# A change to a kernel

A Trainium2 kernel in Tile. Each change is traced through the code before it is run; then its result is given, and at the end why.

## The inputs

From the reference program:

~~~python
D_MODEL = 1024
BATCH = 1
SEQ = 1024
DEPTH = 1
DEC_BATCH = 8
DEC_SEQ = 4
PAST_LEN = 8192
PAGE_SIZE = 128
D_LRU = D_MODEL // 2
LRU_BLOCKS = 8
LRU_BW = D_LRU // LRU_BLOCKS
CONV_W = 4
LRU_C = 8.0
D_RWKV = D_MODEL - D_LRU
RWKV_HEAD = 64
RWKV_HEADS = D_RWKV // RWKV_HEAD
R_DECAY = 64
R_ICLR = 64
R_GATE = 128
D_MIX = D_LRU + D_RWKV
RWKV_PROJ_W = 3 * D_RWKV + R_DECAY + R_ICLR + R_GATE
IN_W = 2 * D_LRU + RWKV_PROJ_W
D_FF = 256 * ((8 * D_MODEL // 3 + 255) // 256)
N_MOD = 9
NORM_EPS = 1e-6
GN_EPS = 64e-5
L2_EPS = 1e-12
kernel_name = "hybrid_rglru_rwkv7_adaln_step"
~~~

The reference program's inputs, by name, type and shape:

~~~text
x_prompt: float32 [1, 1024, 1024]
x_sample: float32 [8, 4, 1024]
c_prompt: float32 [1, 1024]
c_sample: float32 [8, 1024]
state_lru_conv: float32 [1, 8, 3, 512]
state_lru_h: float32 [1, 8, 512]
state_rwkv_shift: float32 [1, 8, 1792]
state_rwkv_wkv: float32 [1, 8, 8, 64, 64]
w_ada: float32 [1, 1024, 9216]
b_ada: float32 [1, 9216]
ffn1_norm: float32 [1, 1024]
ffn1_w_gate: float32 [1, 1024, 2816]
ffn1_w_up: float32 [1, 1024, 2816]
ffn1_w_down: float32 [1, 2816, 1024]
mix_norm: float32 [1, 1024]
w_in: float32 [1, 1024, 2816]
w_out: float32 [1, 1024, 1024]
lru_conv_w: float32 [1, 4, 512]
lru_conv_b: float32 [1, 512]
lru_wx: float32 [1, 8, 64, 64]
lru_bx: float32 [1, 512]
lru_wa: float32 [1, 8, 64, 64]
lru_ba: float32 [1, 512]
lru_lambda: float32 [1, 512]
rwkv_mu: float32 [1, 1792]
rwkv_w0: float32 [1, 512]
rwkv_w2: float32 [1, 64, 512]
rwkv_a0: float32 [1, 512]
rwkv_a2: float32 [1, 64, 512]
rwkv_g2: float32 [1, 128, 512]
rwkv_k_k: float32 [1, 512]
rwkv_k_a: float32 [1, 512]
rwkv_r_k: float32 [1, 8, 64]
rwkv_ln_w: float32 [1, 512]
rwkv_ln_b: float32 [1, 512]
ffn2_norm: float32 [1, 1024]
ffn2_w_gate: float32 [1, 1024, 2816]
ffn2_w_up: float32 [1, 1024, 2816]
ffn2_w_down: float32 [1, 2816, 1024]
final_norm: float32 [1024]
~~~

## The kernel

This version passes the check below. Parts that the changes do not touch are left out, as marked.

~~~python
import numpy as np
from contextlib import ExitStack
import concourse.bass as bass
import concourse.tile as tile
from concourse import mybir
F32 = mybir.dt.float32
F32R = mybir.dt.float32r
AF = mybir.ActivationFunctionType
ALU = mybir.AluOpType
PSUM = bass.MemoryType.PSUM
D, NP, NB, TS = 1024, 1024, 8, 4
T = NP + NB * TS
KD = D // 128
DFF = 2816
NH = DFF // 128
CH = [(0, 384), (384, 384), (768, 288)]
PL = NP - 768
NORM_EPS = 1e-6
GROUPS = [(0, 3), (3, 4)] + [(g, g + 3) for g in range(4, 22, 3)]
DL = 0.6065306597126334
CL = 64
NC = NP // CL
GN_EPS = 64e-5
L2_EPS = 1e-12
V_N1, V_NM, V_N2, V_NF = 72, 80, 88, 96
V_CW, V_CB, V_BX, V_BA, V_LAM = 104, 120, 124, 128, 132
V_MU, V_W0, V_A0, V_KK, V_KA, V_RK, V_LNW, V_LNB = 136, 150, 154, 158, 162, 166, 170, 174
def trunk(tc, a):
    nc = tc.nc
    es = ExitStack()
    const = es.enter_context(tc.tile_pool(name="const", bufs=1, reuse_waits="tile"))
    PL_, m = {}, {}
    def split(raw, hi, lo):
        nc.scalar.activation(hi, raw, AF.Copy)
        nc.vector.tensor_tensor(lo, raw, hi.bitcast(F32), op=ALU.subtract)
    def weight(src):
        r = PL_["w"].tile([128, 1024], F32, "wr", "wr")
        nc.sync.dma_start(r if len(src.shape) == 2 else r.rearrange("p (k o) -> p k o", k=src.shape[1]), src)
        h = PL_["w"].tile([128, 1024], F32R, "wh", "wh")
        l = PL_["w"].tile([128, 1024], F32R, "wl", "wl")
        split(r, h, l)
        return h, l
    def mm3(ps, parts):
        n = len(parts)
        for i, (wh, wl, xh, xl) in enumerate(parts):
            nc.tensor.matmul(ps, wh, xl, start=(i == 0), stop=False)
            nc.tensor.matmul(ps, wl, xh, start=False, stop=False)
            nc.tensor.matmul(ps, wh, xh, start=False, stop=(i == n - 1))
    class Pool:
        def __init__(self, pool, bufs):
            self.pool, self.bufs = pool, bufs
        def tile(self, shape, dt, tag, name):
            return self.pool.tile(shape, dt, tag=tag, name=name, bufs=self.bufs[tag])
    def opened(ph, name, bufs, **kw):
        return Pool(ph.enter_context(tc.tile_pool(name=name, bufs=1, **kw, reuse_waits="tile")), bufs)
    P = opened(es, "ps", {"mm": 3, "q": 2, "wu": 2, "py": 1}, space=PSUM)
    fn = [0]
    def F(shape, name):
        fn[0] += 1
        return P.tile(shape, F32, tag=("mm", "q", "wu", "mm", "q", "wu", "mm")[fn[0] % 7], name=name)
    def MM(shape, name):
        return P.tile(shape, F32, tag="mm", name=name)
    def PY(shape, name):
        return P.tile(shape, F32, tag="py", name=name)
    vec = const.tile([128, 178], F32, name="vec")
    nc.sync.dma_start(vec, a["vec"])
    cT = const.tile([128, KD, 32], F32, name="cT")
    nc.vector.memset(cT, 0.0)
    ctr = const.tile([128, KD, 9], F32, name="ctr")
    nc.sync.dma_start(ctr, a["cT"])
    nc.scalar.activation(cT[:, :, 0:9], ctr, AF.Silu)
    ones = const.tile([128, 1], F32, name="ones")
    nc.vector.memset(ones, 1.0 / D)
    ident = const.tile([128, 128], F32, name="ident")
    from concourse.masks import make_identity
    make_identity(nc, ident)
    eps = const.tile([128, 1], F32, name="eps")
    nc.vector.memset(eps, NORM_EPS)
    hp = es.enter_context(tc.tile_pool(name="hp", bufs=1, reuse_waits="tile"))
    PL_["mc"] = es.enter_context(tc.tile_pool(name="mc", bufs=1, side="right", reuse_waits="tile"))
    mod = const.tile([128, 72, 9], F32, name="mod")
    E = const.tile([128, 9], F32, name="E")
# ... lines 83 to 85 left out
    def ada(b, ps_, sp):
        t0, st = (b, KD) if b < KD else (2 * b, 1)
        ps = ps_([128, 256], "adaps")
        for hf in range(2):
            w = PL_["w"].tile([128, 1024], F32, "wr", "wa").rearrange("p (q o) -> p q o", q=4)
# ... lines 91 to 96 left out
        r = sp.tile([128, 256], F32, tag="adar", name="adar")
# ... lines 98 to 104 left out
    def coeff(s, i, k, gcol):
        nc.vector.scalar_tensor_tensor(s[:, k, :], mod[:, 8 * i + k, :], 1.0,
                                       vec[:, gcol + k:gcol + k + 1].to_broadcast([128, 9]), op0=ALU.add, op1=ALU.mult)
    def rstd_of(ci, ps_, sp):
        c, n = CH[ci]
        b = n // 4
        acc = sp.tile([128, n], F32, tag="acc", name="nacc")
        for k in range(KD):
            if k == 0:
                nc.scalar.activation(acc, x[:, 0, c:c + n], AF.Square)
            else:
                sq = sp.tile([128, n], F32, tag="sq", name="nsq")
# ... lines 117 to 121 left out
        rn = sp.tile([128, 4], F32, tag="rn", name="rn")
# ... lines 123 to 127 left out
        rs = sp.tile([128, n], F32, tag="rs", name="nrs")
        nc.scalar.activation(rs, pb, AF.Copy)
        return rs
    def norm(k, ci, rs, sc, i_sh, h, sp):
        c, n = CH[ci]
        np_ = n if ci < 2 else PL
        t = sp.tile([128, n], F32, tag="t", name="nt")
        sh = mod[:, 8 * i_sh + k, :]
        nc.vector.scalar_tensor_tensor(t[:, 0:np_], x[:, k, c:c + np_], sc[:, k, 0:1], rs[:, 0:np_],
                                       op0=ALU.mult, op1=ALU.mult)
        hi, lo = h[ci][0][:, k, 0:np_], h[ci][1][:, k, 0:np_]
        nc.scalar.activation(hi, t[:, 0:np_], AF.Identity, bias=sh[:, 0:1])
        nc.vector.scalar_tensor_tensor(lo, t[:, 0:np_], sh[:, 0:1], hi.bitcast(F32), op0=ALU.add, op1=ALU.subtract)
    def norm_samples(rs, sc, i_sh, h, sp):
        t = sp.tile([128, KD, 32], F32, tag="t", name="nts")
        tk = t.rearrange("p k (b s) -> p k b s", b=NB)
        xs = x[:, :, NP:T]
        nc.vector.tensor_tensor(t, xs, rs[:, PL:PL + 32].unsqueeze(1).to_broadcast([128, KD, 32]), op=ALU.mult)
        nc.vector.tensor_tensor(tk, tk, sc[:, :, 1:9].unsqueeze(3).to_broadcast([128, KD, NB, TS]), op=ALU.mult)
        nc.vector.tensor_tensor(tk, tk, mod[:, 8 * i_sh:8 * i_sh + 8, 1:9].unsqueeze(3).to_broadcast([128, KD, NB, TS]), op=ALU.add)
        split(t, h[2][0][:, :, PL:PL + 32], h[2][1][:, :, PL:PL + 32])
    def acc_x(ps, ci, ob, g, gs):
        c, n = CH[ci]
        np_ = n if ci < 2 else PL
        nc.vector.scalar_tensor_tensor(x[:, ob, c:c + np_], ps[:, 0:np_], g[:, ob, 0:1], x[:, ob, c:c + np_],
                                       op0=ALU.mult, op1=ALU.add)
        if np_ < n:
            nc.vector.tensor_tensor(sacc[:, ob, :], ps[:, np_:n], sacc[:, ob, :], op=ALU.add)
    sacc = const.tile([128, KD, 32], F32, name="sacc")
    def add_samples(g):
        sv = sacc.rearrange("p k (b s) -> p k b s", b=NB)
        nc.vector.tensor_tensor(sv, sv, g[:, :, 1:9].unsqueeze(3).to_broadcast([128, KD, NB, TS]), op=ALU.mult)
        nc.vector.tensor_tensor(x[:, :, NP:T], x[:, :, NP:T], sacc, op=ALU.add)
    def ffn(pre, h, gc, sp, hid, done, bg=iter(())):
        nc.vector.memset(sacc, 0.0)
        for g0, g1 in GROUPS:
            ms = list(range(g0, g1))
            hid_t = []
            for m in ms:
# ... lines 167 to 170 left out
                fh = hid.tile([128, T], F32R, tag="fh", name="fh")
                fl = hid.tile([128, T], F32R, tag="fl", name="fl")
                hid_t.append((fh, fl))
                for ci, (c, n) in enumerate(CH):
# ... lines 175 to 179 left out
                    sg = sp.tile([128, n], F32, tag="t", name="sg")
                    nc.scalar.activation(sg, pg, AF.Silu)
                    hf = sp.tile([128, n], F32, tag="t", name="hf")
# ... lines 183 to 199 left out
    dram = es.enter_context(tc.tile_pool(name="dram", bufs=1, space=bass.MemoryType.DRAM))
    RW = 2304
    dC = [dram.tile([NP, RW], F32, name=f"dc{h}") for h in range(2)]
    MN = (256, 0)
    OV = (0, 2048)
    O2, OT, OG = 1024, 1536, 1792
    dKs = dram.tile([2, 2, 32, 2, 192], F32, name="dks")
    dM = dram.tile([4, NC, 128, 64], F32, name="dm")
    dGs = dram.tile([2, 2, 32, 2, 128], F32, name="dgs")
    dAs = dram.tile([128, 4, 2, 32], F32, name="das")
    dBV = dram.tile([2, 64, 2, 2, T], F32, name="dbv")
    dY = dram.tile([4, 128, T], F32, name="dy")
    dT1 = dram.tile([4, NC, 2, 32, 32], F32, name="dt1")
    def rows(h, off, n):
        return dC[h][:, off:off + n].rearrange("(c s) f -> s c f", s=CL)
    def smp(ap, w=TS):
        return ap.rearrange("p (b s) -> p b s", s=w)
    def chk(ap, w=CL):
        return ap.rearrange("p (c s) -> p c s", s=w)
    def mixer_consts():
        m = {}
        g2 = PL_['mc'].tile([128, 512], F32, name="g2w")
        nc.sync.dma_start(g2, a["g2"])
        m["g2"] = g2
        for n, sh in (("cmask", [128, 128]), ("smask", [32, 64]), ("bmask", [128, NB]), ("shiftT", [128, 14, NB]),
                      ("convT", [128, 4, NB, 3]), ("h0T", [128, 4, NB])):
            m[n] = PL_['mc'].tile(sh, F32, name=n)
            nc.sync.dma_start(m[n], a[n])
        bo = PL_['mc'].tile([128, 128], F32, name="bo")
# ... lines 229 to 232 left out
        hv = PL_['mc'].tile([128, 178], F32, name="hv")
        nc.vector.tensor_scalar(hv, vec, 0.5, None, op0=ALU.mult)
        m["hv"] = hv
        om = PL_['mc'].tile([128, 14], F32, name="om")
        nc.vector.tensor_scalar(om, vec[:, V_MU:V_MU + 14], -1.0, 1.0, op0=ALU.mult, op1=ALU.add)
        m["om"] = om
        oka = PL_['mc'].tile([128, 4], F32, name="oka")
        nc.vector.tensor_scalar(oka, hv[:, V_KA:V_KA + 4], -1.0, 1.0, op0=ALU.mult, op1=ALU.add)
        m["oka"] = oka
        m["shO"] = PL_['mc'].tile([128, 14, 9], F32, name="shO")
        m["cvO"] = PL_['mc'].tile([128, 4, 9, 3], F32, name="cvO")
        m["hO"] = PL_['mc'].tile([128, 4, 9], F32, name="hO")
        m["pc"] = PL_['mc'].tile([128, NC, 4], F32, name="pc")
        m["pcs"] = PL_['mc'].tile([128, 4, NB], F32, name="pcs")
        e2 = PL_['mc'].tile([128, 1], F32, name="gneps")
# ... lines 248 to 250 left out
        t = [PL_['mc'].tile([128, 4], F32, name=f"spt{i}") for i in range(5)]
# ... lines 252 to 264 left out
        m["sp4"] = PL_['mc'].tile([128, 4], F32, name="sp4")
        m["nsp8"] = PL_['mc'].tile([128, 4], F32, name="nsp8")
# ... lines 267 to 269 left out
        for n in ("lru_wx", "lru_wa"):
            w = PL_['mc'].tile([128, 4, 128], F32, name=n)
# ... lines 272 to 277 left out
    def proj(*tis):
        W = [weight(a["w_in"][ti]) for ti in tis]
        for ci, (c, n) in enumerate(CH):
            for j, w in enumerate(W):
                ps = MM([128, n], "pj") if len(W) == 1 else F([128, n], "pj")
                mm3(ps, [(w[0][:, 128 * k:128 * k + 128], w[1][:, 128 * k:128 * k + 128],
                          h2[ci][0][:, k], h2[ci][1][:, k]) for k in range(KD)])
                yield (ci, c, n, ps) if len(W) == 1 else (j, ci, c, n, ps)
    def evac_pad(R, pad, ps, ci, c, n):
        w = pad + TS
        o_ = pad + NP
        if ci < 2:
            nc.scalar.activation(R[:, pad + c:pad + c + n], ps, AF.Copy)
        else:
            nc.scalar.activation(R[:, pad + c:pad + NP], ps[:, 0:PL], AF.Copy)
            nc.scalar.activation(smp(R[:, o_:o_ + NB * w], w)[:, :, pad:w], smp(ps[:, PL:n]), AF.Copy)
    class Shifted:
        def __init__(self, mi):
            self.mi = mi
            self.xs = S("xs")
        def put(self, ci, c, n, ps):
# ... lines 299 to 306 left out
            if ci < 2:
                self.edge = PL_["sm_"].tile([128, 1], F32, tag="edge", name="edge", bufs=4)
# ... lines 309 to 315 left out
        def end(self):
            return self.xs
    def shifted(mi, wi):
        s = Shifted(mi)
        for p in proj(wi):
            s.put(*p)
        return s.end()
    qn = [0]
    def Q(shape, name):
        qn[0] += 1
        return P.tile(shape, F32, tag=("q", "wu")[qn[0] % 2], name=name)
    def gram(src, X, incl, swap):
        for c0 in range(0, NC, 8):
            pg = Q([128, 8, CL], "pgm")
            for c in range(8):
                t0 = CL * (c0 + c)
                for par in range(2):
                    v, o = slice(64 * par, 64 * par + 64), 64 * (par ^ swap)
                    nc.tensor.matmul(pg[o:o + 64, c], src[v, t0:t0 + CL], X[v, t0:t0 + CL], start=True, stop=True,
                                     tile_position=(64 * par, o))
            gm = PL_['sm_'].tile([128, 8, CL], F32, tag="gm", name="gm")
            nc.vector.tensor_tensor(gm, pg, m["cmask"][:, 64 * incl:64 * incl + 64].unsqueeze(1).to_broadcast([128, 8, CL]), op=ALU.mult)
            yield c0, gm
    def state_side(hp_, j, X):
        for h in range(2):
            nc.gpsimd.dma_start(rows(h, MN[h] + 128 * (4 * h + hp_) + 64 * j, CL), chk(X[64 * h:64 * h + 64, 0:NP]))
    def value_side(hp_, j, c0, gm):
        for h in range(2):
            nc.gpsimd.dma_start(rows(h, MN[h] + 128 * (4 * (1 - h) + hp_) + 64 * j, CL)[:, c0:c0 + 8], gm[64 * h:64 * h + 64])
    def prep_k(hp_, wa, k_=None):
# ... lines 346 to 348 left out
        for ci, (c, n) in enumerate(CH):
# ... lines 350 to 362 left out
        nc.vector.tensor_copy(m["pc"][:, :, hp_:hp_ + 1], Pp[:, :, CL:CL + 1])
# ... lines 364 to 366 left out
        st = Q([128, 9, 2], "st")
        rn = PL_['sm_'].tile([128, 9, 2], F32, tag="rn", name="rn")
# ... lines 369 to 387 left out
        A = S("A")
# ... lines 389 to 396 left out
        D_ = nc.gpsimd.dma_start
# ... lines 398 to 405 left out
    def grams_s(hp_, j, kt, bt, X):
        pg = [Q([32, 2, 32], "pgs") for par in range(2)]
        for kb, src in ((0, kt), (1, bt)):
            for par in range(2):
                v = slice(64 * par, 64 * par + 64)
                nc.tensor.matmul(pg[par][:, kb], src[v, NP:T], X[v, NP:T], start=True, stop=True, tile_position=(64 * par, 0))
        for par in range(2):
            gm = PL_['sm_'].tile([32, 2, 32], F32, tag="gms", name="gms")
            nc.vector.tensor_tensor(gm, pg[par], m["smask"][:, 32 * j:32 * j + 32].unsqueeze(1).to_broadcast([32, 2, 32]), op=ALU.mult)
            nc.gpsimd.dma_start(dGs[par, hp_ % 2, :, hp_ // 2].rearrange("s (k j t) -> s k j t", k=2, j=2)[:, :, j], gm)
    def prep_rv(hp_, kt, bt, Pp, Ps):
        col = lambda t, i: t[:, i + hp_:i + hp_ + 1]
        D_ = nc.gpsimd.dma_start
        r_ = shifted(hp_, 8 + hp_)
        nc.vector.tensor_tensor(chk(r_[:, 0:NP]), chk(r_[:, 0:NP]), Pp[:, :, 1:CL + 1], op=ALU.mult)
        nc.vector.tensor_tensor(smp(r_[:, NP:T]), smp(r_[:, NP:T]), Ps[:, :, 1:5], op=ALU.mult)
        state_side(hp_, 1, r_)
        D_(dAs[:, hp_, 1], r_[:, NP:T])
        bv = S("bv")
        nc.vector.tensor_tensor(bv, r_, kt, op=ALU.mult)
        rk = PL_['sm_'].tile([128, 128], F32, tag="rk", name="rk")
        nc.vector.tensor_scalar(rk, m["bo"], col(vec, V_RK), None, op0=ALU.mult)
        for c0, gm in gram(kt, r_, 1, 1):
            value_side(hp_, 1, c0, gm)
        for c0, gm in gram(bt, r_, 1, 0):
            for h in range(2):
                D_(rows(h, MN[h] + OG + 64 * hp_, CL)[:, c0:c0 + 8], gm[64 * h:64 * h + 64])
        grams_s(hp_, 1, kt, bt, r_)
        v_ = shifted(8 + hp_, 16 + hp_)
        for ci, (c, n) in enumerate(CH):
            ps = Q([128, n], "pbo")
            nc.tensor.matmul(ps, rk, bv[:, c:c + n], start=True, stop=True)
            nc.vector.tensor_tensor(bv[:, c:c + n], ps, v_[:, c:c + n], op=ALU.mult)
        for par in range(2):
            D_(dBV[hp_ % 2, :, hp_ // 2, par], bv[64 * par:64 * par + 64])
        for s in range(9):
            n = 128 if s < 8 else 32
            pt = Q([128, 3, 128], "ptr")
            for j, src in enumerate((kt, bt, v_)):
                nc.tensor.transpose(pt[0:n, j, :], src[:, 128 * s:128 * s + n], ident)
            if s % 2 == 0:
                kb = PL_['sm_'].tile([128, 2, 2, 3, 64], F32, tag="kbv", name="kbv", bufs=3)
            nc.scalar.activation(kb[0:n, s % 2].rearrange("p a j v -> p j a v"), pt[0:n].rearrange("p j (a v) -> p j a v", a=2), AF.Copy)
            if s == 8:
                nc.scalar.dma_start(dKs[:, hp_ % 2, :, hp_ // 2].rearrange("a t f -> t a f"), kb[0:32, 0].rearrange("p a j v -> p a (j v)"))
            elif s % 2:
                for par in range(2):
                    o2 = O2 + 64 * (4 * par + hp_)
                    for j, h, off in ((0, 1 - par, MN[1 - par] + o2), (1, par, MN[par] + o2), (2, 1 - par, OV[1 - par] + 64 * hp_)):
                        nc.scalar.dma_start(dC[h][128 * (s - 1):128 * (s + 1), off:off + 64].rearrange("(b r) f -> r b f", r=128), kb[:, :, par, j])
    def trow(par, g, s0, t0):
        off = MN[par] + OT + 64 * g + t0
        return dC[par][:, off:off + 32].rearrange("(c s) t -> c s t", s=CL)[:, s0:s0 + 32]
    def inverse(b):
        D_ = nc.gpsimd.dma_start
        M = PL_["iv"].tile([128, 32, 32], F32, tag="iM", name="iM")
        Tt = PL_["iv"].tile([128, 1024], F32, tag="iT", name="iT")
        tmp = PL_["iv"].tile([128, 1024], F32, tag="iX", name="iX")
# ... lines 464 to 466 left out
        for q, par, h, r0 in parts:
# ... lines 468 to 476 left out
        for q, par, h, r0 in parts:
# ... lines 478 to 482 left out
    def last_on(*engines):
        tr = nc.cur_bb.bb.instructions
        return [next(i for i in reversed(tr) if i.engine == e.engine) for e in engines]
    def merge(b, M, tmp):
        D_ = nc.gpsimd.dma_start
        st = ExitStack()
        for i in last_on(nc.tensor, nc.scalar, nc.sync):
            st.enter_context(tc.issue_after(i))
        mb = dM[2 * b:2 * b + 2].rearrange("g c s t -> (g c) s t")
        gc = slice(2 * b, 2 * b + 2)
        MA = M
        TX = tmp.rearrange("p (n t) -> p n t", t=32)
        for par in range(2):
            r0 = 64 * par
            nc.sync.dma_start(MA[r0:r0 + 32], mb[:, r0:r0 + 32, 32:64].rearrange("n s t -> s n t"))
            nc.sync.dma_start(TX[r0:r0 + 32], dT1[gc, :, par].rearrange("g c s t -> s (g c) t"))
            for g in range(2):
                nc.sync.dma_start(TX[r0 + 32:r0 + 64, NC * g:NC * g + NC], trow(par, 2 * b + g, 32, 32).rearrange("c s t -> s c t"))
        for half in range(2):
            pa = P.tile([128, NC, 32], F32, tag="py", name="pa")
            for n in range(NC):
                for par in range(2):
                    r0 = 64 * par
                    nc.tensor.matmul(pa[r0 + 32:r0 + 64, n, :], MA[r0:r0 + 32, NC * half + n, :], TX[r0:r0 + 32, NC * half + n, :],
                                     start=True, stop=True, tile_position=(r0, r0 + 32))
            for par in range(2):
                r0 = 64 * par + 32
                nc.scalar.activation(MA[r0:r0 + 32, NC * half:NC * half + NC], pa[r0:r0 + 32], AF.Copy)
        for half in range(2):
            pa = P.tile([128, NC, 32], F32, tag="py", name="pa")
            for n in range(NC):
                for par in range(2):
                    r0 = 64 * par
                    nc.tensor.matmul(pa[r0:r0 + 32, n, :], MA[r0 + 32:r0 + 64, NC * half + n, :], TX[r0 + 32:r0 + 64, NC * half + n, :],
                                     start=True, stop=True, tile_position=(r0 + 32, r0))
            for par in range(2):
                r0 = 64 * par
                nc.scalar.activation(TX[r0:r0 + 32, NC * half:NC * half + NC], pa[r0:r0 + 32], AF.Copy)
                D_(trow(par, 2 * b + half, 0, 32).rearrange("c s t -> s c t"), TX[r0:r0 + 32, NC * half:NC * half + NC])
        st.close()
    QS = [(q, q // 2, q % 2, slice(32 * q, 32 * q + 32)) for q in range(4)]
    def vterm(ps, gm, kb, stop):
        for g2 in range(2):
            for q, par, g1, qs in QS:
                nc.tensor.matmul(ps[qs, g2, :], gm[qs, g2, 0:32], kb[qs, g2, 128:192], start=(g2 == 0), stop=stop and g2 == 1,
                                 tile_position=(32 * q, 32 * q))
    def mterm(ps, gm, U):
        for g2 in range(2):
            for q, par, g1, qs in QS:
                nc.tensor.matmul(ps[qs, g2, :], gm[qs, g2, 64:96], U[qs, g2, :], start=True, stop=True, tile_position=(32 * q, 32 * q))
    def yterm(ps, gm, kb, U, j, start, stop):
        for g2 in range(2):
            for q, par, g1, qs in QS:
                nc.tensor.matmul(ps[qs, g2, :], gm[qs, g2, 32 + 64 * j:64 + 64 * j], kb[qs, g2, 128:192] if j == 0 else U[qs, g2, :],
                                 start=start and g2 == 0, stop=stop and g2 == 1, tile_position=(32 * q, 32 * q))
    def pairs(f):
        for g in range(4):
            for par in range(2):
                f(g, par, slice(64 * par, 64 * par + 64), g == 0)
    def chain():
        mm = nc.tensor.matmul
        def load(c):
            ch = PL_['rg'].tile([128, 2560], F32, tag="ch", name="ch")
            X2 = PL_['rg'].tile([128, 8, 64], F32, tag="X2", name="X2")
            for h in range(2):
                r = slice(64 * h, 64 * h + 64)
                nc.sync.dma_start(ch[r, 256 * h:256 * h + RW], dC[h][CL * c:CL * c + CL])
                nc.sync.dma_start(X2[r, 4 - 4 * h:8 - 4 * h].rearrange("p g v -> p (g v)"), dC[h][CL * c:CL * c + CL, OV[h]:OV[h] + 256])
            x1 = lambda par: ch[:, 0:256].rearrange("p (g v) -> p g v", g=4) if par else ch[:, 2304:2560].rearrange("p (g v) -> p g v", g=4)
            v4 = lambda o, n: ch[:, 256 + o:256 + o + n].rearrange("p (g t) -> p g t", t=64)
            return x1, X2, ch[:, 256:1280].rearrange("p (h j t) -> p h j t", h=8, j=2), v4(O2, 512), v4(OT, 256), v4(OG, 256)
        nxt = load(0)
        for par in range(2):
            nc.vector.memset(nxt[0](par)[64 * par:64 * par + 64], 0.0)
        for c in range(NC):
            x1, X2, L1, L2, tt, g2_ = nxt
            nxt = load(c + 1) if c + 1 < NC else None
            pcb = m["pc"][:, c, :].unsqueeze(2).to_broadcast([128, 4, 64])
            Sd = PL_['stp'].tile([128, 4, 64], F32, tag="Sd", name="Sd")
            for par in range(2):
                v = slice(64 * par, 64 * par + 64)
                nc.vector.tensor_tensor(Sd[v], x1(par)[v], pcb[v], op=ALU.mult)
            pw = P.tile([128, 4, 64], F32, tag="wu", name="pw")
            pairs(lambda g, par, v, st: mm(pw[v, g], L1[:, 4 * par + g, 0], x1(par)[:, g], start=True, stop=True, tile_position=(0, 64 * par)))
            W = PL_['stp'].tile([128, 4, 64], F32, tag="W", name="W")
            nc.scalar.activation(W, pw, AF.Copy)
            pu = P.tile([128, 4, 64], F32, tag="wu", name="pu")
            pairs(lambda g, par, v, st: mm(pu[v, g], tt[v, g], W[v, g], start=True, stop=True, tile_position=(64 * par, 64 * par)))
            nc.scalar.activation(X2[0:64, 0:4], pu[0:64], AF.Copy)
            nc.vector.tensor_copy(X2[64:128, 4:8], pu[64:128])
            pd = P.tile([128, 4, 64], F32, tag="wu", name="pd")
            pairs(lambda g, par, v, st: mm(pd[v, g], L2[:, 4 * par + g], X2[:, 4 * par + g], start=True, stop=True, tile_position=(0, 64 * par)))
            t = PL_['stp'].tile([128, 4, 64], F32, tag="t", name="St")
            nc.vector.tensor_tensor(t, pd, pcb, op=ALU.mult)
            if nxt:
                for par in range(2):
                    v = slice(64 * par, 64 * par + 64)
                    nc.vector.tensor_tensor(nxt[0](par)[v], t[v], Sd[v], op=ALU.add)
            else:
                nc.vector.tensor_tensor(t, t, Sd, op=ALU.add)
                nc.gpsimd.dma_start(a["p_wkv"], t)
            e = c % 2
            if e == 0:
                py = P.tile([128, 2, 4, 64], F32, tag="py", name="py")
            pairs(lambda g, par, v, st: mm(py[v, e, g], L1[:, 4 * par + g, 1], x1(par)[:, g], start=st and e == 0, stop=False, tile_position=(0, 64 * par)))
            pairs(lambda g, par, v, st: mm(py[v, e, g], g2_[v, g], X2[v, 4 * par + g], start=False, stop=(g == 3 and e == 1),
                                           tile_position=(64 * par, 64 * par)))
            if e:
                post(py.rearrange("p c a v -> p (c a) v"), CL * (c - 1))
    def group_norm(py, nh, o):
        tl = lambda n, sh: o(sh, F32, n)
        mu = tl("gmu", [128, nh])
        nc.vector.tensor_reduce(mu.unsqueeze(2), py, axis=mybir.AxisListType.X, op=ALU.add)
        nc.vector.tensor_scalar(mu, mu, 1.0 / 64, None, op0=ALU.mult)
        yc = tl("yc", [128, nh, 64])
        nc.vector.tensor_tensor(yc, py, mu.unsqueeze(2).to_broadcast([128, nh, 64]), op=ALU.subtract)
        sq = tl("ysq", [128, nh, 64])
        nc.scalar.activation(sq, yc, AF.Square)
        va = tl("gva", [128, nh])
        nc.vector.tensor_reduce(va.unsqueeze(2), sq, axis=mybir.AxisListType.X, op=ALU.add)
        nc.scalar.activation(va, va, AF.Sqrt, scale=1.0 / 64, bias=m["gneps"])
        nc.vector.reciprocal(va, va)
        nc.vector.tensor_tensor(yc, yc, va.unsqueeze(2).to_broadcast([128, nh, 64]), op=ALU.mult)
        return yc
    def gated(t0, w, src, o, tag):
        bv = o([128, 4, w], F32, "bvl")
        nc.gpsimd.dma_start(bv, dBV.rearrange("g v p a t -> (g v) (p a) t")[:, :, t0:t0 + w])
        o1 = o([128, 4, w], F32, "o1")
        for j in range(4):
# ... lines 612 to 615 left out
        pg = P.tile([128, 4, w], F32, tag=tag, name="pgt")
        for j in range(4):
            nc.tensor.matmul(pg[:, j], m["g2"][:, 128 * j:128 * j + 128], m["sgd"][:, t0:t0 + w], start=True, stop=True)
        for j in range(4):
            nc.vector.scalar_tensor_tensor(o1[:, j], o1[:, j], vec[:, V_LNB + j:V_LNB + j + 1], pg[:, j], op0=ALU.add, op1=ALU.mult)
        return o1
    def post(py, t0):
        o = lambda sh, dt, n: PL_["gn_"].tile(sh, dt, tag=n, name=n)
        yc = group_norm(py, 8, o)
        pt = P.tile([128, 2, 2, 2, CL], F32, tag="q", name="ptY")
        for c in range(2):
            for p in range(2):
                nc.tensor.transpose(pt[:, c, p].rearrange("p a t -> p (a t)"), yc[:, 4 * c + 2 * p:4 * c + 2 * p + 2].rearrange("p a b -> p (a b)"), ident)
        o1 = gated(t0, 2 * CL, lambda j: pt[:, :, j // 2, j % 2, :], o, "q")
        ci = t0 // 384
        hi, lo = m["y"][ci]
        c = t0 - CH[ci][0]
        split(o1, hi[:, 4:8, c:c + 2 * CL], lo[:, 4:8, c:c + 2 * CL])
    def post_s(py, o):
        yc = group_norm(py, 2, o)
        pt = P.tile([128, 128], F32, tag="mm", name="ptS")
        nc.tensor.transpose(pt, yc[:, 0:2].rearrange("p a b -> p (a b)"), ident)
        ys = o([128, 128], F32, "ys")
        nc.scalar.activation(ys, pt, AF.Copy)
        y2 = o([128, 4, 32], F32, "y2")
        for g2 in range(2):
            for g1 in range(2):
                for par in range(2):
                    q = 32 * (2 * par + g1)
                    nc.gpsimd.dma_start(y2[64 * g1:64 * g1 + 64, 2 * g2 + par], ys[64 * g2:64 * g2 + 64, q:q + 32])
        return gated(NP, 32, lambda j: y2[:, j].unsqueeze(1), o, "mm")
    def sample_rwkv():
        late = PL_["mc"].tile([128, 4, 32], F32, name="late")
        pa, pb = S("spa"), S("spb")
        lay = {"ar": (pa, 0, 256), "kb": (pa, 256, 384), "gm": (pa, 640, 256), "y2": (pa, 896, 128),
               "W0": (pb, 0, 128), "W1": (pb, 128, 128), "U0": (pb, 256, 128), "U1": (pb, 384, 128), "yc": (pb, 512, 128),
               "ysq": (pb, 640, 128), "bvl": (pb, 640, 128), "ys": (pb, 768, 128), "x2": (pb, 896, 64), "gmu": (pb, 960, 2), "gva": (pb, 962, 2)}
        def o(sh, dt, n):
            if n == "o1":
                return late
            t, c0, w = lay[n]
            r = t[:, c0:c0 + w]
            if len(sh) == 3:
                r = r.rearrange("p (a b) -> p a b", a=sh[1])
            if len(sh) == 4:
                r = r.rearrange("p (a b c) -> p a b c", a=sh[1], b=sh[2])
            return r
# ... lines 663 to 670 left out
        def from_state(j, ps_small):
            out = o([128, 2, 64], F32, f"W{j}")
            nc.vector.tensor_copy(out, ps_small)
            for g2 in range(2):
                ps = P.tile([128, NB, 64], F32, tag="mm", name="psS")
# ... lines 676 to 686 left out
        pw = P.tile([128, 2, 64], F32, tag="mm", name="pws")
        vterm(pw, gm, kb, True)
        W = from_state(0, pw)
        U = W
        for i in range(TS - 1):
            pu = P.tile([128, 2, 64], F32, tag="mm", name="pus")
            mterm(pu, gm, U)
            U = o([128, 2, 64], F32, f"U{i % 2}")
            nc.vector.tensor_tensor(U, pu, W, op=ALU.add)
        py = P.tile([128, 2, 64], F32, tag="mm", name="pys")
# ... lines 697 to 699 left out
        for g2 in range(2):
# ... lines 701 to 704 left out
            for l in range(2):
                g = 2 * g2 + l
                ps = P.tile([128, NB, 64], F32, tag="mm", name="psN")
# ... lines 708 to 717 left out
    def lru(f):
        col = lambda i: vec[:, i + f:i + f + 1]
        R = LR("R", 3 + NP + 56)
        Rs = smp(R[:, 3 + NP:3 + NP + 56], 7)
        nc.vector.memset(R[:, 0:3], 0.0)
        nc.vector.tensor_copy(Rs[:, :, 0:3], m["convT"][:, f])
        for ci, c, n, ps in proj(f):
            evac_pad(R, 3, ps, ci, c, n)
        nc.vector.tensor_copy(m["cvO"][:, f, 0, :], R[:, NP:NP + 3])
        nc.vector.tensor_copy(m["cvO"][:, f, 1:9, :], Rs[:, :, 4:7])
        xc = LR("xc")
        for j in (3, 0, 1, 2):
            w = vec[:, V_CW + 4 * j + f:V_CW + 4 * j + f + 1]
            for out, src in ((xc[:, 0:NP], R[:, j:j + NP]), (smp(xc[:, NP:T]), Rs[:, :, j:j + 4])):
                if j == 3:
                    nc.scalar.activation(out, src, AF.Identity, scale=w, bias=col(V_CB))
                else:
                    nc.vector.scalar_tensor_tensor(out, src, w, out, op0=ALU.mult, op1=ALU.add)
        gx, ga = LR("gx"), LR("ga")
        for ci, (c, n) in enumerate(CH):
            for w, dst, vb in ((m["wg"][0], gx, V_BX), (m["wg"][1], ga, V_BA)):
                ps = P.tile([128, n], F32, tag="mm", name="pgl")
                nc.tensor.matmul(ps, w[:, f, :], xc[:, c:c + n], start=True, stop=True)
                nc.scalar.activation(dst[:, c:c + n], ps, AF.Sigmoid, bias=col(vb))
        nc.vector.tensor_tensor(gx, gx, xc, op=ALU.mult)
        th = xc
        nc.scalar.activation(th, ga, AF.Tanh, scale=m["sp4"][:, f:f + 1])
        nc.scalar.activation(ga, ga, AF.Exp, scale=m["nsp8"][:, f:f + 1])
        nc.scalar.activation(th, th, AF.Sqrt)
        nc.vector.scalar_tensor_tensor(th, ga, 1.0, th, op0=ALU.add, op1=ALU.mult)
        nc.vector.tensor_tensor(gx, gx, th, op=ALU.mult)
        a0, b0 = smp(ga[:, NP:T])[:, :, 0:1], smp(gx[:, NP:T])[:, :, 0:1]
        t = PL_['sm_'].tile([128, NB, 1], F32, tag="lt", name="lt")
        nc.vector.tensor_tensor(t, a0, m["h0T"][:, f].unsqueeze(2), op=ALU.mult)
        nc.vector.tensor_tensor(b0, b0, t, op=ALU.add)
        nc.vector.memset(a0, 0.0)
        h = gx
        nc.vector.tensor_tensor_scan(h, ga, gx, 0.0, ALU.mult, ALU.add)
        nc.vector.tensor_copy(m["hO"][:, f, 0:1], h[:, NP - 1:NP])
        nc.vector.tensor_copy(m["hO"][:, f, 1:9].unsqueeze(2), smp(h[:, NP:T])[:, :, 3:4])
        ge = LR("ge")
        for ci, c, n, ps in proj(4 + f):
            nc.scalar.activation(ge[:, c:c + n], ps, AF.Gelu_apprx_tanh)
        nc.vector.tensor_tensor(ge, h, ge, op=ALU.mult)
        nc.gpsimd.dma_start(dY[f], ge)
    def w_out(done):
        for half in range(2):
            W = []
            for og in range(2):
                W.append([weight(a["w_out"][4 * half + 2 * j:4 * half + 2 * j + 2, :, 512 * og:512 * og + 512].rearrange("k p o -> p k o")) for j in range(2)])
                for ci, og_ in [(ci, og) for ci in range(3)] if half == 0 else [] if og == 0 else [(ci, g) for ci in range(3) for g in range(2)]:
                    c, n = CH[ci]
                    for o in range(4):
                        ps = MM([128, n], "po")
                        w = [(W[og_][k // 2], slice(512 * (k % 2) + 128 * o, 512 * (k % 2) + 128 * o + 128)) for k in range(4)]
                        mm3(ps, [(w[k][0][0][:, w[k][1]], w[k][0][1][:, w[k][1]],
                                  m["y"][ci][0][:, 4 * half + k], m["y"][ci][1][:, 4 * half + k]) for k in range(4)])
                        acc_x(ps, ci, 4 * og_ + o, g2c, None)
                    if half == 1 and og_ == 1:
                        if ci == 2:
                            add_samples(g2c)
                        done(ci)
    def h_tile(nm, ci):
        return tuple(hp.tile([128, KD, CH[ci][1]], F32R, tag=f"h{ci}{p}", name=f"h{ci}{p}{nm}") for p in "hl")
    def h_tiles(nm):
        return [h_tile(nm, ci) for ci in range(3)]
    def normed(nm, ps_, sp, sc, i_sh):
        h = []
        def done(ci):
            r = rstd_of(ci, ps_, sp)
            h.append(h_tile(nm, ci))
            for k in range(KD):
                norm(k, ci, r, sc, i_sh, h, sp)
            if ci == 2:
                norm_samples(r, sc, i_sh, h, sp)
        return h, done
    xT = a["xT"].rearrange("(k p) t -> p k t", p=128)
    sc1 = const.tile([128, KD, 9], F32, name="sc1")
    sc2 = const.tile([128, KD, 9], F32, name="sc2")
    sc3 = const.tile([128, KD, 9], F32, name="sc3")
    g1c = const.tile([128, KD, 9], F32, name="g1c")
    g3c = const.tile([128, KD, 9], F32, name="g3c")
    g2c = mod[:, 40:48, :]
    dX = dram.tile([128, KD, T], F32, name="dx")
    def ffn_pools(ph):
        hid = ph.enter_context(tc.tile_pool(name="hid", bufs=3, side="right", reuse_waits="tile"))
        sp = opened(ph, "sp", {"t": 3, "sq": 2, "acc": 1, "rs": 2, "adar": 1, "rn": 2}, side="right")
        return hid, sp
    with ExitStack() as ph:
        xp = ph.enter_context(tc.tile_pool(name="xp", bufs=1, reuse_waits="tile"))
        x = xp.tile([128, KD, T], F32, tag="x", name="x")
# ... lines 809 to 811 left out
        for ci, (c, n) in enumerate(CH):
# ... lines 813 to 835 left out
        h2, norm2 = normed("2", PY, sp, sc2, 3)
        def done(ci):
            norm2(ci)
            c, n = CH[ci]
            nc.sync.dma_start(dX[:, :, c:c + n], x[:, :, c:c + n])
        ffn("ffn1", h1, g1c, sp, hid, done, bg=bg)
        for _ in bg:
            pass
    with ExitStack() as ph:
        PL_["w"] = opened(ph, "w1", {"wr": 2, "wh": 2, "wl": 2}, side="right")
        ml = ph.enter_context(tc.tile_pool(name="ml", bufs=1, side="right", reuse_waits="tile"))
        wa = ph.enter_context(tc.tile_pool(name="wap", bufs=1, reuse_waits="tile")).tile([128, T], F32, name="wa")
        lr = opened(ph, "lr", {"r": 4})
        PL_["iv"] = ph.enter_context(tc.tile_pool(name="iv", bufs=1, reuse_waits="tile"))
        sl = opened(ph, "sl", {"s": 4})
        ll = opened(ph, "ll", {"l": 6})
        PL_["sm_"] = ph.enter_context(tc.tile_pool(name="sm", bufs=2, reuse_waits="tile"))
        def S(name, n=T):
            return sl.tile([128, n], F32, "s", name)
        def Lg(name, n=T):
            return ll.tile([128, n], F32, "l", name)
        def LR(name, n=T):
            return lr.tile([128, n], F32, "r", name)
        m["w2"] = ml.tile([128, 512], F32, name="w2a2")
# ... lines 860 to 864 left out
        nc.scalar.activation(wa[0:64], xw[0:64], AF.Tanh)
        nc.scalar.activation(wa[64:128], xw[64:128], AF.Copy)
        rst = m["rst"] = ml.tile([128, T], mybir.dt.bfloat16, name="rst")
        nc.vector.memset(rst, 1.0)
        nc.vector.memset(rst[:, 0:NP:CL], 0.0)
        nc.vector.memset(rst[:, NP:T:TS], 0.0)
        kp = [prep_k(0, wa, first[1].end()), prep_k(1, wa)]
        z = PL_["sm_"].tile([128, 8, CL], F32, tag="gm", name="zt").rearrange("p a b -> p (a b)")[0:32].rearrange("p (c t) -> p c t", t=32)
        nc.vector.memset(z, 0.0)
        for g in range(4):
            for par in range(2):
                nc.gpsimd.dma_start(trow(par, g, 32, 0).rearrange("c s t -> s c t"), z)
        iv0 = inverse(0)
        lru(0)
# ... lines 879 to 886 left out
        sgd = PL_["mc"].tile([128, T], F32, tag="sgd", name="sgd")
# ... lines 888 to 893 left out
        merge(1, *iv1)
        lru(3)
        late = sample_rwkv()
    PL_["w"] = opened(es, "w2", {"wr": 2, "wh": 4, "wl": 4}, side="right")
    x = es.enter_context(tc.tile_pool(name="xp2", bufs=1, reuse_waits="tile")).tile([128, KD, T], F32, tag="x", name="x2")
    with ExitStack() as ph:
        PL_["rg"] = ph.enter_context(tc.tile_pool(name="rg", bufs=2, side="right", reuse_waits="tile"))
        PL_["stp"] = opened(ph, "stp", {"Sd": 1, "W": 2, "t": 1}, side="right")
        PL_["gn_"] = opened(ph, "gn", {"gmu": 2, "gva": 2, "yc": 1, "ysq": 1, "bvl": 1, "o1": 1}, side="right")
        m["y"] = h_tiles("y")
        nc.vector.memset(sacc, 0.0)
        for c, n in CH:
            nc.sync.dma_start(x[:, :, c:c + n], dX[:, :, c:c + n])
        for f in range(4):
            yr = PL_["w"].tile([128, T], F32, "wr", "yr")
            nc.sync.dma_start(yr, dY[f])
            for ci, (c, n) in enumerate(CH):
                split(yr[:, c:c + n], m["y"][ci][0][:, f], m["y"][ci][1][:, f])
        split(late, m["y"][2][0][:, 4:8, PL:PL + 32], m["y"][2][1][:, 4:8, PL:PL + 32])
        with tc.high_priority(3000):
            chain()
        sp = opened(ph, "sp2", {"t": 2, "sq": 2, "acc": 1, "rs": 1, "rn": 1}, side="right")
        h3, norm3 = normed("3", MM, sp, sc3, 6)
        w_out(norm3)
        nc.sync.dma_start(a["shO"], m["shO"])
        nc.sync.dma_start(a["cvO"], m["cvO"])
        nc.sync.dma_start(a["hO"], m["hO"])
    with ExitStack() as ph:
        hid, sp = ffn_pools(ph)
        yT = a["yT"].rearrange("(k p) t -> p k t", p=128)
        def final(ci):
            c, n = CH[ci]
            r = rstd_of(ci, PY, sp)
            yo = hp.tile([128, KD, n], F32, tag=f"h{ci}h", name="yo")
            for k in range(KD):
                nc.vector.scalar_tensor_tensor(yo[:, k], x[:, k, c:c + n], vec[:, V_NF + k:V_NF + k + 1], r, op0=ALU.mult, op1=ALU.mult)
                if k % 4 == 3:
                    nc.sync.dma_start(yT[:, k - 3:k + 1, c:c + n], yo[:, k - 3:k + 1])
        ffn("ffn2", h3, g3c, sp, hid, final)
    es.close()
def layout(i):
    f = lambda n: np.asarray(i[n])
    L = {}
    xt = np.concatenate([f("x_prompt").reshape(NP, D), f("x_sample").reshape(NB * TS, D)], 0)
# ... lines 938 to 940 left out
    w = f("w_ada")[0].reshape(2, 4, 128, 72, 128)
    order = [t for j in range(KD) for t in (j, KD + j)] + list(range(2 * KD, 72))
    L["w_ada"] = w[:, :, :, order].reshape(2, 4, 128, 36, 256).transpose(3, 0, 2, 1, 4)
    for p in ("ffn1", "ffn2"):
        for n in ("gate", "up"):
# ... lines 946 to 964 left out
    L["smask"] = (np.concatenate([t > p, t >= p], 1) & np.tile(p // TS == t // TS, (1, 2)))[0:32].astype(np.float32)
    L["bmask"] = (p // TS == np.arange(NB)[None, :]).astype(np.float32)
    return {k: np.ascontiguousarray(v) for k, v in L.items()}
_OUTS = {"yT": (D, T), "p_wkv": (128, 4, 64), "s_wkv": (128, 4, NB, 64), "shO": (128, 14, 9), "cvO": (128, 4, 9, 3), "hO": (128, 4, 9)}
def kernel(**inputs):
# ... lines 970 to 974 left out
    for n, v in arrays.items():
        a[n] = nc.dram_tensor(f"in_{n}", v.shape, mybir.dt.from_np(v.dtype), kind="ExternalInput").ap()
    for n, shape in _OUTS.items():
        a[n] = nc.dram_tensor(f"out_{n}", shape, F32, kind="ExternalOutput").ap()
# ... lines 979 to 983 left out
    sh, cv, ho = g("shO"), g("cvO"), g("hO")
    pw = g("p_wkv").reshape(2, 64, 4, 64).transpose(2, 0, 3, 1).reshape(1, 1, 8, 64, 64)
# ... lines 986 to 993 left out
~~~

## The check

Each version is built for the chip and then run in the instruction-level simulator with its race detector on. The run must end, and the outputs must be finite and agree with the reference within bounds. A version can fail by a data race, a semaphore race, a deadlock, NaN or inf, wrong values, a read of memory that it has not written, or a refusal by the build. The simulator fills memory that was never written with NaN and refuses most reads of bytes that still belong to an earlier tile. Tile gives a tile its slot at its first write; tiles of one tag take their slots in the order in which the code first writes them, while other ready work may be reordered; a deadlock over slots is found when the kernel is built.

## Change 1, to the kernel above

~~~diff
--- before.py
+++ after.py
@@ -1,5 +1,5 @@
 import numpy as np
-from contextlib import ExitStack
+from contextlib import ExitStack, contextmanager
 import concourse.bass as bass
 import concourse.tile as tile
 from concourse import mybir
@@ -551,44 +551,61 @@
             x1 = lambda par: ch[:, 0:256].rearrange("p (g v) -> p g v", g=4) if par else ch[:, 2304:2560].rearrange("p (g v) -> p g v", g=4)
             v4 = lambda o, n: ch[:, 256 + o:256 + o + n].rearrange("p (g t) -> p g t", t=64)
             return x1, X2, ch[:, 256:1280].rearrange("p (h j t) -> p h j t", h=8, j=2), v4(O2, 512), v4(OT, 256), v4(OG, 256)
+        fill = w_out()
+        need = lambda n: [next(fill, None) for _ in range(n)]
+        late = None
+        hot = lambda: tc.high_priority(3000)
         nxt = load(0)
         for par in range(2):
             nc.vector.memset(nxt[0](par)[64 * par:64 * par + 64], 0.0)
         for c in range(NC):
             x1, X2, L1, L2, tt, g2_ = nxt
-            nxt = load(c + 1) if c + 1 < NC else None
-            pcb = m["pc"][:, c, :].unsqueeze(2).to_broadcast([128, 4, 64])
-            Sd = PL_['stp'].tile([128, 4, 64], F32, tag="Sd", name="Sd")
-            for par in range(2):
-                v = slice(64 * par, 64 * par + 64)
-                nc.vector.tensor_tensor(Sd[v], x1(par)[v], pcb[v], op=ALU.mult)
-            pw = P.tile([128, 4, 64], F32, tag="wu", name="pw")
-            pairs(lambda g, par, v, st: mm(pw[v, g], L1[:, 4 * par + g, 0], x1(par)[:, g], start=True, stop=True, tile_position=(0, 64 * par)))
-            W = PL_['stp'].tile([128, 4, 64], F32, tag="W", name="W")
-            nc.scalar.activation(W, pw, AF.Copy)
-            pu = P.tile([128, 4, 64], F32, tag="wu", name="pu")
-            pairs(lambda g, par, v, st: mm(pu[v, g], tt[v, g], W[v, g], start=True, stop=True, tile_position=(64 * par, 64 * par)))
-            nc.scalar.activation(X2[0:64, 0:4], pu[0:64], AF.Copy)
-            nc.vector.tensor_copy(X2[64:128, 4:8], pu[64:128])
-            pd = P.tile([128, 4, 64], F32, tag="wu", name="pd")
-            pairs(lambda g, par, v, st: mm(pd[v, g], L2[:, 4 * par + g], X2[:, 4 * par + g], start=True, stop=True, tile_position=(0, 64 * par)))
-            t = PL_['stp'].tile([128, 4, 64], F32, tag="t", name="St")
-            nc.vector.tensor_tensor(t, pd, pcb, op=ALU.mult)
-            if nxt:
+            with hot():
+                nxt = load(c + 1) if c + 1 < NC else None
+                pcb = m["pc"][:, c, :].unsqueeze(2).to_broadcast([128, 4, 64])
+                Sd = PL_['stp'].tile([128, 4, 64], F32, tag="Sd", name="Sd")
                 for par in range(2):
                     v = slice(64 * par, 64 * par + 64)
-                    nc.vector.tensor_tensor(nxt[0](par)[v], t[v], Sd[v], op=ALU.add)
-            else:
-                nc.vector.tensor_tensor(t, t, Sd, op=ALU.add)
-                nc.gpsimd.dma_start(a["p_wkv"], t)
-            e = c % 2
-            if e == 0:
-                py = P.tile([128, 2, 4, 64], F32, tag="py", name="py")
-            pairs(lambda g, par, v, st: mm(py[v, e, g], L1[:, 4 * par + g, 1], x1(par)[:, g], start=st and e == 0, stop=False, tile_position=(0, 64 * par)))
-            pairs(lambda g, par, v, st: mm(py[v, e, g], g2_[v, g], X2[v, 4 * par + g], start=False, stop=(g == 3 and e == 1),
-                                           tile_position=(64 * par, 64 * par)))
-            if e:
-                post(py.rearrange("p c a v -> p (c a) v"), CL * (c - 1))
+                    nc.vector.tensor_tensor(Sd[v], x1(par)[v], pcb[v], op=ALU.mult)
+                pw = P.tile([128, 4, 64], F32, tag="wu", name="pw")
+                pairs(lambda g, par, v, st: mm(pw[v, g], L1[:, 4 * par + g, 0], x1(par)[:, g], start=True, stop=True, tile_position=(0, 64 * par)))
+                W = PL_['stp'].tile([128, 4, 64], F32, tag="W", name="W")
+                nc.scalar.activation(W, pw, AF.Copy)
+            need(1)
+            with hot():
+                pu = P.tile([128, 4, 64], F32, tag="wu", name="pu")
+                pairs(lambda g, par, v, st: mm(pu[v, g], tt[v, g], W[v, g], start=True, stop=True, tile_position=(64 * par, 64 * par)))
+                nc.scalar.activation(X2[0:64, 0:4], pu[0:64], AF.Copy)
+                nc.vector.tensor_copy(X2[64:128, 4:8], pu[64:128])
+            need(1)
+            if late:
+                with hot():
+                    post_b(*late)
+                late = None
+            with hot():
+                pd = P.tile([128, 4, 64], F32, tag="wu", name="pd")
+                pairs(lambda g, par, v, st: mm(pd[v, g], L2[:, 4 * par + g], X2[:, 4 * par + g], start=True, stop=True, tile_position=(0, 64 * par)))
+                t = PL_['stp'].tile([128, 4, 64], F32, tag="t", name="St")
+                nc.vector.tensor_tensor(t, pd, pcb, op=ALU.mult)
+                if nxt:
+                    for par in range(2):
+                        v = slice(64 * par, 64 * par + 64)
+                        nc.vector.tensor_tensor(nxt[0](par)[v], t[v], Sd[v], op=ALU.add)
+                else:
+                    nc.vector.tensor_tensor(t, t, Sd, op=ALU.add)
+                    nc.gpsimd.dma_start(a["p_wkv"], t)
+                e = c % 2
+                if e == 0:
+                    py = P.tile([128, 2, 4, 64], F32, tag="py", name="py")
+                pairs(lambda g, par, v, st: mm(py[v, e, g], L1[:, 4 * par + g, 1], x1(par)[:, g], start=st and e == 0, stop=False, tile_position=(0, 64 * par)))
+                pairs(lambda g, par, v, st: mm(py[v, e, g], g2_[v, g], X2[v, 4 * par + g], start=False, stop=(g == 3 and e == 1),
+                                               tile_position=(64 * par, 64 * par)))
+                if e:
+                    late = (post_a(py.rearrange("p c a v -> p (c a) v")), CL * (c - 1))
+            need(1)
+        post_b(*late)
+        for _ in fill:
+            pass
     def group_norm(py, nh, o):
         tl = lambda n, sh: o(sh, F32, n)
         mu = tl("gmu", [128, nh])
@@ -619,9 +636,12 @@
         for j in range(4):
             nc.vector.scalar_tensor_tensor(o1[:, j], o1[:, j], vec[:, V_LNB + j:V_LNB + j + 1], pg[:, j], op0=ALU.add, op1=ALU.mult)
         return o1
-    def post(py, t0):
-        o = lambda sh, dt, n: PL_["gn_"].tile(sh, dt, tag=n, name=n)
-        yc = group_norm(py, 8, o)
+    def gn_tile(sh, dt, n):
+        return PL_["gn_"].tile(sh, dt, tag=n, name=n)
+    def post_a(py):
+        return group_norm(py, 8, gn_tile)
+    def post_b(yc, t0):
+        o = gn_tile
         pt = P.tile([128, 2, 2, 2, CL], F32, tag="q", name="ptY")
         for c in range(2):
             for p in range(2):
@@ -760,7 +780,7 @@
             nc.scalar.activation(ge[:, c:c + n], ps, AF.Gelu_apprx_tanh)
         nc.vector.tensor_tensor(ge, h, ge, op=ALU.mult)
         nc.gpsimd.dma_start(dY[f], ge)
-    def w_out(done):
+    def w_out():
         for half in range(2):
             W = []
             for og in range(2):
@@ -773,10 +793,22 @@
                         mm3(ps, [(w[k][0][0][:, w[k][1]], w[k][0][1][:, w[k][1]],
                                   m["y"][ci][0][:, 4 * half + k], m["y"][ci][1][:, 4 * half + k]) for k in range(4)])
                         acc_x(ps, ci, 4 * og_ + o, g2c, None)
+                        yield
                     if half == 1 and og_ == 1:
                         if ci == 2:
                             add_samples(g2c)
-                        done(ci)
+                        norm3(ci)
+    @contextmanager
+    def in_order(engine):
+        traced = nc.cur_bb.bb.instructions
+        n = len(traced)
+        yield
+        prev = None
+        for i in traced[n:]:
+            if i.engine == engine.engine:
+                if prev is not None:
+                    tc.add_manual_dep(i, prev.name, mybir.DependencyInfo(mybir.DependencyClass.NoSync, mybir.DependencyReason.DATA), reason="order")
+                prev = i
     def h_tile(nm, ci):
         return tuple(hp.tile([128, KD, CH[ci][1]], F32R, tag=f"h{ci}{p}", name=f"h{ci}{p}{nm}") for p in "hl")
     def h_tiles(nm):
@@ -891,9 +923,9 @@
         lru(2)
         prep_rv(2, *kp[2])
         prep_rv(3, *kp[3])
+        late = sample_rwkv()
         merge(1, *iv1)
         lru(3)
-        late = sample_rwkv()
     PL_["w"] = opened(es, "w2", {"wr": 2, "wh": 4, "wl": 4}, side="right")
     x = es.enter_context(tc.tile_pool(name="xp2", bufs=1, reuse_waits="tile")).tile([128, KD, T], F32, tag="x", name="x2")
     with ExitStack() as ph:
@@ -910,11 +942,10 @@
             for ci, (c, n) in enumerate(CH):
                 split(yr[:, c:c + n], m["y"][ci][0][:, f], m["y"][ci][1][:, f])
         split(late, m["y"][2][0][:, 4:8, PL:PL + 32], m["y"][2][1][:, 4:8, PL:PL + 32])
-        with tc.high_priority(3000):
-            chain()
         sp = opened(ph, "sp2", {"t": 2, "sq": 2, "acc": 1, "rs": 1, "rn": 1}, side="right")
         h3, norm3 = normed("3", MM, sp, sc3, 6)
-        w_out(norm3)
+        with in_order(nc.tensor):
+            chain()
         nc.sync.dma_start(a["shO"], m["shO"])
         nc.sync.dma_start(a["cvO"], m["cvO"])
         nc.sync.dma_start(a["hO"], m["hO"])
~~~

### Trace

1. Hunks in order.
- The import gains `contextmanager`.
- `chain`: `fill = w_out()` becomes a generator, pulled by `need(1)` three times per trip. The body is cut into `hot()` blocks. `post` is deferred through a local `late`. Touched: PSUM tags `mm`, `wu`, `py`, `q`; `m["y"]`, `x`, `sacc`, pool `w2`, tag `yc`.
- `post` is split into `post_a` (group norm, tiles of `gn_`) and `post_b` (transposes into `ptY`, `gated`, `split` into `m["y"][ci][..][:, 4:8]`).
- `w_out` yields after each `acc_x` and calls `norm3` by name.
- New `in_order`: NoSync edges between consecutive traced instructions of one engine.
- `late = sample_rwkv()` moves ahead of `merge(1, *iv1)` and `lru(3)`.
- `sp2` and `normed("3", ...)` move before `chain()`, which runs inside `in_order(nc.tensor)`.

2. Yields of `w_out`. The inner loop is `for o in range(4)` with one yield each.
- half 0, og 0: three `(ci, og)` pairs, 12 yields (1 to 12).
- half 0, og 1: yields 13 to 24.
- half 1, og 0: the list is `[]`, so no yield; only two `weight` calls.
- half 1, og 1: `[(ci, g) for ci in range(3) for g in range(2)]`, six pairs. Yields 25 to 28 are (0,0), 29 to 32 (0,1), 33 to 36 (1,0), 37 to 40 (1,1), 41 to 44 (2,0), 45 to 48 (2,1).

NC = 1024 // 64 = 16 trips of three pulls is 48 pulls, so trip c takes pulls 3c+1, 3c+2, 3c+3. Only the last `add_samples(g2c)` and `norm3(2)` remain for `for _ in fill`.

3. What each half reads. The operand is `m["y"][ci][0][:, 4 * half + k]` and the same in `[1]`, over the whole chunk width. Half 0 reads rows 0 to 3. These are written by `split(yr[:, c:c + n], m["y"][ci][0][:, f], ...)` for f = 0..3 and all ci, traced before `chain()`. Pulls 1 to 24, trips 0 to 7, therefore have their writers ahead of them.

Half 1 reads rows 4 to 7. Their writers are `split(late, ...[:, 4:8, PL:PL + 32])` for the sample columns of chunk 2, and `split(o1, hi[:, 4:8, c:c + 2 * CL], ...)` in `post_b`.

4. When `post_b` is traced. On odd c, `late` is set with t0 = 64(c−1). It is consumed in trip c+1, after the second pull. So:

| Trip | t0 | Chunk, local columns |
|---|---|---|
| 2 | 0 | 0, 0:128 |
| 4 | 128 | 0, 128:256 |
| 6 | 256 | 0, 256:384 |
| 8 | 384 | 1, 0:128 |
| 10 | 512 | 1, 128:256 |
| 12 | 640 | 1, 256:384 |
| 14 | 768 | 2, 0:128 |
| after the loop | 896 | 2, 128:256 |

5. Chunk 0 in half 1. Pull 25 is the first pull of trip 8; it traces four `weight` calls and the first `mm3` on chunk 0. Chunk 0 rows 4 to 7 were completed in trip 6. Pulls 25 to 32 cover trips 8, 9 and the first two pulls of trip 10, all with written operands.

Do the weight slots suffice? `wh` and `wl` have 4 slots, all held by half 0's four weights. Their last readers are in pull 24 or earlier, before the matmuls that need the new weights, so the PE chain has no cycle here.

6. Chunk 1 in half 1: is it complete at its first read? Pull 33 is the third pull of trip 10 (3·10+3). It resumes after yield 32 and runs `norm3(0)`. It then traces `mm3` for (ci=1, og_=0, o=0), with n = 384. The first matmul is `nc.tensor.matmul(ps, wh, xl, start=(i == 0), ...)`, with xl = `m["y"][1][1][:, 4]`, all 384 columns.

At this point `post_b` has been traced for t0 = 384 and 512, giving columns 0:256. Columns 256:384 (tokens 640 to 767) are written only in trip 12, after pull 38. Dependencies follow trace order, so that later `split` is a write after these reads and waits for them.

`in_order` confirms the direction. The transposes into `ptY` of trip 12, which feed that `split`, come behind the matmuls of pulls 33 to 38 on the tensor engine. Pulls 33 to 38 read columns 256:384 of rows 4 to 7 before anything writes them under this tile. Pulls 39 and 40 come after the write.

7. What those bytes hold. `h_tile` allocates with `tag=f"h{ci}{p}"` from `hp`, whose `bufs=1`. `m["y"] = h_tiles("y")` thus takes the slots `h1h` and `h1l`, last used by `h2[1]`. `norm` filled `h2[1]` over all k and all 384 columns. The new tile got the slot at `split(yr...)`, which wrote only rows 0 to 3. Rows 4 to 7, columns 256:384, still belong to `h12`'s tiles, and the simulator refuses such a read. This holds on every schedule.

8. Chunk 2 has the same defect later. Pull 41, the second pull of trip 13, reads `m["y"][2]` rows 4 to 7, columns 0:288. Only 256:288 are written then; 0:128 come in trip 14 and 128:256 after pull 48.

9. Could a slot deadlock stop the build first?
- `norm3(0)` at pull 33 first writes the `h03` tiles of tags `h0h` and `h0l`. The y chunk 0 tile has its last write in trip 6 and its last read in pull 32.
- `norm3(1)` runs at pull 41. The y chunk 1 tile has its last write in trip 12 and its last read in pull 40.
- `norm3(2)` runs after `post_b(*late)` and pull 48.
- `yc` has one slot: the tile from trip c is read by `post_b` in trip c+1, and the next is written in trip c+2.
- `py` has one bank, released by the group norm in its odd trip; `norm3` uses `MM`, not `PY`.
- `ptY` and `pgt` take the two `q` slots within one `post_b`.
- `mm` tiles are drained by `acc_x` in the same pull. The `mm` use inside `rstd_of` is in lines left out.

Every holder's readers precede the next tile's first write, so the printed lines show no cycle.

10. Remaining places.
- `sacc` is zeroed before `chain()`, and `x` is loaded from `dX` before the first `acc_x`.
- `norm3` is bound before `chain()` is called, and the `late` inside `chain` is local.
- `in_order` chains each tensor instruction to its predecessor in trace order, which points the same way as the data edges.
- `sp2` was already opened within the same `ph` beside `rg`, `stp` and `gn`, so the set of live pools is unchanged.
- The moved `sample_rwkv()` follows `prep_rv(3, ...)`, which writes `dKs`, `dGs`, `dAs` and `dBV`. Its loads are in lines left out. Its `spa` and `spb` use tag `s`, which the printed `merge` and `lru` bodies do not allocate directly.

11. Weighing. The fault of steps 6 and 7 is fixed by trace order and met first, at pull 33 in trip 10; chunk 2's is met later. A build-time cycle through the new edges is possible only through unseen lines and is not supported by the printed ones. The forecast is that the build succeeds and the simulator stops at the matmul reading `m["y"][1]` rows 4 to 7, columns 256:384, which still hold the earlier tile's data.

Verdict before the run: it reads memory that it has not written, or goes out of bounds (chance of passing: 2 in 100).

### Result

The version read memory that it had not written, or went out of bounds.

~~~text
RuntimeError: Attempt to read data for sbuf tensor h1ly_11970 (id: 909) accessed memory that's potentially conflicting with
  - h1l2_7317 (line 813, 
~~~

## Trying a fix

Step 6 found this: h1ly is `m["y"][1][1]`, the `xl` that pull 33 reads; h1l2, cut off after its line 813, is step 7's earlier holder. Pulls 33 to 40 must follow trip 12's `post_b`, and step 8's pulls 41 to 48 the last one.

~~~diff
--- before.py
+++ after.py
@@ -553,5 +553,9 @@
             return x1, X2, ch[:, 256:1280].rearrange("p (h j t) -> p h j t", h=8, j=2), v4(O2, 512), v4(OT, 256), v4(OG, 256)
         fill = w_out()
-        need = lambda n: [next(fill, None) for _ in range(n)]
+        left = [32]
+        def need(n):
+            for _ in range(min(n, left[0])):
+                left[0] -= 1
+                next(fill, None)
         late = None
         hot = lambda: tc.high_priority(3000)
@@ -582,4 +586,6 @@
                 with hot():
                     post_b(*late)
+                if late[1] + 2 * CL == CH[2][0]:
+                    left[0] += 8
                 late = None
             with hot():
~~~

Pulls stop at 32 until t0 = 640 is posted in trip 12, whose third pull is then pull 33. Pull 40 falls in trip 15, and chunk 2 waits for `for _ in fill`, after the last `post_b`. `norm3(0)` and `norm3(1)` still follow their chunks' last reads. No tile is added. A second fault in left-out lines, such as one met by the moved `sample_rwkv()`, remains possible; a pass is likelier. Chance of passing: 83 in 100.

The patched version passed the check.

The pass confirms that holding pull 33 until t0 = 640 is posted and pull 41 until after the loop clears the refusal; it was not run on a chip. The patch cures the fault, with slightly more order than needed: `norm3(0)` and `norm3(1)` resume with pulls 33 and 41, so they wait too, though their own chunks are finished. It gives up eight of 48 pulls inside the loop. Neither gate was tested alone.

## Why change 1 failed

The rule comes from the code and the message: a read must be traced after the write of its bytes under that tile. In the passing kernel `w_out(norm3)` followed `chain()`, so every `post` came before the first read of rows 4 to 7.

A chip would be harmed too (not run): the matmuls would multiply leftover `h2` values, and `acc_x` would add the products into `x`.

The trace in hindsight. Steps 6 and 7 decided it, and both hold. Steps 9 and 10 left `rstd_of` and `sample_rwkv` open on left-out lines. The first result settles step 9's doubt for the failing version, since the build found no cycle. The patched version keeps the moved `sample_rwkv()` and passes, which settles that doubt for the check only. Step 8's chunk 2 fault was never met in a run: the first run stopped earlier, and the patched version holds those pulls back.

To carry over. When a consumer generator is interleaved into its producer's loop at a fixed number of pulls per trip, number the pulls. Check that each read is traced after the writes, deferred ones included, that supply the bytes it reads. Pulls 1 to 24 may run ahead of `post_b`, since they read only rows 0 to 3.
